# A change to a kernel

A Trainium2 kernel in Tile. Each change is traced through the code before it is run; then its result is given, and at the end why.

## The inputs

From the reference program:

~~~python
D_MODEL = 1024
BATCH = 1
SEQ = 512
DEPTH = 1
HEAD_DIM = 64
NSA_HEADS = 8
NSA_KV_GROUPS = 2
NSA_GROUP = NSA_HEADS // NSA_KV_GROUPS
NSA_WIDTH = NSA_HEADS * HEAD_DIM
NSA_KV_WIDTH = NSA_KV_GROUPS * HEAD_DIM
CMP_BLOCK = 32
CMP_STRIDE = 16
CMP_SPAN = CMP_BLOCK // CMP_STRIDE
CMP_HIDDEN = 256
SLC_BLOCK = 64
SLC_RATIO = SLC_BLOCK // CMP_STRIDE
SLC_TOPK = 16
OVERLAP_W = (1, 2, 2, 2, 1)
WINDOW = 512
WIN_QBLOCK = 128
REL_BUCKETS = 32
REL_MAX_DIST = 128
RWKV_HEADS = 8
RWKV_WIDTH = RWKV_HEADS * HEAD_DIM
LORA_W = 64
LORA_A = 64
LORA_G = 128
GN_EPS = 64e-5
D_FF = 2816
CONV_WIDTH = 3
RMS_EPS = 1e-6
NEG_INF = -1e30
FORCE = 1e9
RWKV_SIZES = (RWKV_WIDTH, RWKV_WIDTH, RWKV_WIDTH, LORA_W, LORA_A, LORA_G)
RWKV_IN_WIDTH = sum(RWKV_SIZES)
RWKV_SPLITS = tuple(np.cumsum(RWKV_SIZES)[:-1].tolist())
IN_WIDTH = sum(IN_SIZES)
IN_SPLITS = tuple(np.cumsum(IN_SIZES)[:-1].tolist())
kernel_name = 'hybrid_nsa_rwkv7_convffn'
~~~

The reference program's inputs, by name, type and shape:

~~~text
x: float32 [1, 512, 1024]
attn_norm_g: float32 [1, 1024]
w_in: float32 [1, 1024, 5144]
rel_bias: float32 [32, 8]
q_norm_g: float32 [1, 64]
k_norm_g: float32 [1, 64]
cmp_pe_k: float32 [1, 32, 64]
cmp_w1_k: float32 [1, 2048, 256]
cmp_w2_k: float32 [1, 256, 64]
cmp_pe_v: float32 [1, 32, 64]
cmp_w1_v: float32 [1, 2048, 256]
cmp_w2_v: float32 [1, 256, 64]
rwkv_mu: float32 [1, 1792]
rwkv_w0: float32 [1, 512]
rwkv_w2: float32 [1, 64, 512]
rwkv_a0: float32 [1, 512]
rwkv_a2: float32 [1, 64, 512]
rwkv_g2: float32 [1, 128, 512]
rwkv_k_k: float32 [1, 512]
rwkv_k_a: float32 [1, 512]
rwkv_r_k: float32 [1, 8, 64]
rwkv_ln_g: float32 [1, 512]
rwkv_ln_b: float32 [1, 512]
w_proj_a: float32 [1, 512, 1024]
w_proj_b: float32 [1, 512, 1024]
w_out: float32 [1, 1024, 1024]
ffn_norm_g: float32 [1, 1024]
w_up: float32 [1, 1024, 5632]
conv_w: float32 [1, 3, 5632]
conv_b: float32 [1, 5632]
w_down: float32 [1, 2816, 1024]
~~~

## The kernel

This version passes the check below. Parts that the changes do not touch are left out, as marked.

~~~python
import functools
import itertools
import math
from contextlib import ExitStack
import numpy as np
import concourse.bass as bass
import concourse.tile as tile
from concourse import mybir
from concourse._compat import with_exitstack
F32 = mybir.dt.float32
F32R = mybir.dt.float32r
I32 = mybir.dt.int32
# ... lines 13 to 15 left out
PSUM = bass.MemoryType.PSUM
DRAM = bass.MemoryType.DRAM
S = 512
D = 1024
NT = S // 128
KT = D // 128
DH = 64
H = 8
NH2 = H // 2
C = 64
NCH = S // C
# ... lines 27 to 30 left out
NEG = -1e30
# ... lines 32 to 43 left out
    _n += _cnt
NROWS = _n
NR0 = ROWS["ffn_norm_g"][0]
DBG = {}
def consts_array():
    p = np.arange(128)
    q = np.arange(128)
    ident = np.eye(128)
# ... lines 52 to 58 stand in the diff
        m = np.maximum(n, 1).astype(np.float32)
        ratio = np.log(m / np.float32(16)) / np.float32(math.log(8.0))
        large = np.minimum(16 + (ratio * np.float32(16)).astype(np.int32), 31)
        return np.where(n < 16, n, large)
    dist = 255 - np.arange(384)
    oh = np.zeros((33, dist.size), np.float32)
    ok = dist >= 0
    oh[bucket(np.maximum(dist, 0)), np.arange(dist.size)] = ok
# ... lines 67 to 69 left out
def hybrid_block(ctx: ExitStack, tc: tile.TileContext, A: dict, out: bass.AP):
    nc = tc.nc
    v, sc, te = nc.vector, nc.scalar, nc.tensor
# ... lines 73 to 78 left out
    cp = ctx.enter_context(tc.tile_pool(name="const", bufs=1))
    ps = ctx.enter_context(tc.tile_pool(name="psum", bufs=1, space=PSUM))
    hp = ctx.enter_context(tc.tile_pool(name="hT", bufs=1))
    dp = ctx.enter_context(tc.tile_pool(name="dram", bufs=1, space=DRAM))
    wp = ctx.enter_context(tc.tile_pool(name="w", bufs=1))
    def pool(name, side="left"):
        cm = tc.tile_pool(name=name, bufs=1, side=side)
# ... lines 86 to 88 left out
    def bank(tag, bufs, shape=(128, 512)):
        return ps.tile(list(shape), F32, name="ps_" + tag, tag=tag, bufs=bufs)
    def mmb():
        return bank("mm", 4)
    def pa():
        return bank("a", 2)
    def pb():
        return bank("b", 2)
    def mm(o, l, r, start, stop):
        te.matmul(o, lhsT=l, rhs=r, start=start, stop=stop)
    def mm_on(o, l, r, stop):
        te.matmul(o, lhsT=l, rhs=r, start=False, stop=stop, skip_group_check=True)
    def act(o, i, f=AF.Copy, **kw):
        sc.activation(o, i, f, **kw)
    def tt(o, a, b, op):
        v.tensor_tensor(o, a, b, op=op)
    def ts(o, a, s1, s2, op0=ALU.mult, op1=ALU.add):
# ... lines 106 to 109 left out
    def stt(o, a, s, b, op0=ALU.mult, op1=ALU.add):
        v.scalar_tensor_tensor(o, a, s, b, op0=op0, op1=op1)
    kc = cp.tile([128, 416], F32, name="kc")
    ident, mask, ones, cmask = kc[:, 0:128], kc[:, 128:256], kc[:, 256:384], kc[:, 384:416]
    prm = cp.tile([128, NROWS], F32, name="prm")
    cw = cp.tile([128, 4, 2 * NF], F32, name="cw")
    xp_cm, xp = pool("x")
    xt = xp.tile([128, NT, D], F32, name="xt")
    eps1 = xp.tile([128, 1], F32, name="eps1")
    v.memset(eps1, 1e-6)
    one = xp.tile([128, 1], F32, name="one")
# ... lines 121 to 125 left out
    for t in range(NT):
        nc.sync.dma_start(xt[:, t], x_in[128 * t:128 * t + 128])
    nc.gpsimd.affine_select(ident, warm, pattern=[[-1, 128]], compare_op=ALU.is_equal, fill=0.0, base=0,
# ... lines 129 to 131 left out
    for name in ("rwkv_mu", "rwkv_w0", "rwkv_a0", "rwkv_k_k", "rwkv_k_a", "rwkv_r_k", "rwkv_ln_g", "rwkv_ln_b"):
        r0, n = ROWS[name]
        src = A[name]
        if name == "rwkv_r_k":
            src = src.rearrange("l h d -> l (h d)")
        nc.gpsimd.dma_start(pra[r0:r0 + n], src[0].rearrange("(r p) -> r p", p=128))
    ang = cp.tile([128, 8], F32, name="ang")
# ... lines 139 to 144 left out
    def rstd(ap, n, eps=1e-6, tag=""):
        p, w = ap.shape
        m, y = (cp.tile([128, 32], F32, name=k, tag=k + tag, bufs=2)[0:p, 0:w] for k in ("rs_m", "rs_y"))
        ts(m, ap, 1.0 / n, eps)
        ts(ap.bitcast(I32), m.bitcast(I32), -0.5, float(0x5f3759df))
        for i in range(3):
            tt(y, ap, ap, ALU.mult)
            stt(y, y, -0.5, m, ALU.mult, ALU.mult)
            stt(ap, y, 1.5, ap, ALU.add, ALU.mult)
    def square_sums(ss, h, xt, t, hf):
        cs = slice(512 * hf, 512 * hf + 512)
        act(h[:, cs], xt[:, t, cs], AF.Square, accum_out=ss[:, t, hf:hf + 1])
    def pair_transposes(gcols, hh, hl, hs, pair):
        cs = slice(256 * pair, 256 * pair + 256)
        pts = [pa(), pa(), pb(), pb()]
        def part(k):
            return pts[k % 4][:, 256 * (k // 4):256 * (k // 4) + 256]
        for j in range(4):
            for k in (j, j + 4):
                for i in range(2):
                    te.transpose(part(k)[:, 128 * i:128 * i + 128], hs[2 * pair + i][:, 128 * k:128 * k + 128], ident)
        for k in range(KT):
            act(hh[:, k, cs], part(k), AF.Copy, scale=gcols[:, k:k + 1])
            stt(hl[:, k, cs], part(k), gcols[:, k:k + 1], hh[:, k, cs].bitcast(F32), ALU.mult, ALU.subtract)
    def norm_tiles(pool_):
        return (cp.tile([128, NT, 2], F32, name="ss", tag="ss"),
                [pool_.tile([128, D], F32, name="h", tag="h", bufs=NT) for _ in range(NT)])
    hh = hp.tile([128, KT, S], F32R, name="hh", tag="hh")
    hl = hp.tile([128, KT, S], F32R, name="hl", tag="hl")
# ... lines 174 to 176 left out
    def weight_tiles():
        def cols(w, o, kt=KT, eng=v):
            return w[:, o:o + 128], kt, 128, eng
        def rows(w, o, n, kt=KT, eng=v):
# ... lines 181 to 191 left out
        yield from rows(w_in, O_Q, 512, eng=[v, pool_, ("spare", pool_), v])
        yield cols(w_in, O_VC)
        yield from rows(w_in, O_KS, 256, eng=[v, ("spare", v)])
        for m in range(NGA):
            yield cols(w_in, O_GA + 128 * m)
        yield from rows(w_in, O_KW, 280, eng=pool_)
# ... lines 198 to 256 left out
    def wload():
# ... lines 258 to 261 left out
        else:
            src, kt, n, eng = nxt
# ... lines 264 to 288 left out
    def wsplit_():
        if loads:
# ... lines 291 to 303 left out
            else:
                hi = wp.tile([128, kt, n], F32R, name="whi", tag="whi", bufs=2)
# ... lines 306 to 309 left out
                lo = wp.tile([128, kt, n], F32R, name="wlo", tag="wlo", bufs=2)
            ahead.append((hi, lo))
            behind.append(lambda: eng.tensor_tensor(lo, raw, hi.bitcast(F32), op=ALU.subtract))
# ... lines 313 to 318 left out
    def split_high():
        wload()
        raw, kt, n, eng = loads.pop(0)
        hi = wp.tile([128, kt, n], F32R, name="whi", tag="whi", bufs=2)
        act(hi, raw)
        def low():
            lo = wp.tile([128, kt, n], F32R, name="wlo", tag="wlo", bufs=2)
            eng.tensor_tensor(lo, raw, hi.bitcast(F32), op=ALU.subtract)
# ... lines 327 to 341 left out
    ssx = xp.tile([128, NT], F32, name="ssx")
# ... lines 343 to 346 left out
    def rstd1(r):
        m, y, z = (xp.tile([128, 1], F32, name=k, tag=k, bufs=2) for k in ("rx_m", "rx_y", "rx_z"))
        act(y, r, AF.Sqrt, scale=1.0 / D, bias=eps1)
        ts(m, r, -0.5 / D, -0.5e-6)
        v.reciprocal(y, y)
        stt(z, y, m, y, ALU.mult, ALU.mult)
        stt(r, z, 1.5, y, ALU.add, ALU.mult)
    omm = cp.tile([128, 14], F32, name="omm")
    w0h, kah, a0h, oma = (cp.tile([128, 4], F32, name=k) for k in ("w0h", "kah", "a0h", "oma"))
    with tc.manual_schedule(engines={getattr(mybir.EngineType, e) for e in ("PE", "Activation", "DVE", "Pool")}):
        pts = [mmb() if k < 4 else pa() if k < 6 else pb() for k in range(KT)]
        for i in range(NWARM):
            mm(pts[7][:, 384:512], warm, warm, True, True)
        hi = wp.tile([128, KT, 128], F32R, name="whi", tag="whi", bufs=2)
        lo = wp.tile([128, KT, 128], F32R, name="wlo", tag="wlo", bufs=2)
        raw = loads.pop(0)[0]
        def turn(t, k):
            te.transpose(pts[k][:, 128 * t:128 * t + 128], hs[t][:, 128 * k:128 * k + 128], ident)
        for t in range(NT):
# ... lines 366 to 368 left out
            cut = (0, 128, D) if t == NT - 1 else (0, D)
            for c0, c1 in zip(cut, cut[1:]):
                ts(hs[t][:, c0:c1], xt[:, t, c0:c1], r, None)
            if t < NT - 1:
                for k in range(KT - t // 2):
                    turn(t, k)
            if t == 1:
                pt = pts[7][:, 384:512]
                te.transpose(pt[:, 0:8], pr0, ident[0:8, 0:8])
                te.transpose(pt[:, 8:8 + NR0], pra, ident[0:NR0, 0:NR0])
# ... lines 379 to 383 left out
        for i in (slice(0, 4), slice(4, 8)):
            nc.gpsimd.tensor_tensor(lo[:, i], raw[:, i], hi[:, i].bitcast(F32), op=ALU.subtract)
        late.append(nc.gpsimd.tensor_copy)
        wsplit()
        for k in range(KT):
            for t in range(NT - 1 - k // 7, NT):
                turn(t, k)
            act(hh[:, k], pts[k], AF.Copy, scale=ang[:, k:k + 1])
            stt(hl[:, k], pts[k], ang[:, k:k + 1], hh[:, k].bitcast(F32), ALU.mult, ALU.subtract)
# ... lines 393 to 396 left out
        p0 = mmb()
# ... lines 398 to 406 left out
    def run(g):
        while True:
            try:
                next(g)
            except StopIteration as e:
                return e.value
    def dense_fm_g(xh, xl, kt=KT):
        hi, lo = wnext(kt, 128)
        p = mmb()
# ... lines 416 to 423 left out
    def dense_fm(xh, xl, kt=KT):
        return run(dense_fm_g(xh, xl, kt))
    gp_cm, gp = pool("tb", "right")
    ab_cm, abp = pool("ab", "right")
    rp_cm, rp = pool("rwkv", "right")
    mp_cm, mp = pool("mixl")
    tp_cm, tp = pool("rtmp")
    AR = mp.tile([128, NH2, NCH, 2, C], F32, name="AR", tag="AR")
    AB = abp.tile([128, NCH, NH2, 2, 128], F32, name="AB")
    BKT = rp.tile([128, NCH, NH2, 2, DH], F32, name="BKT")
# ... lines 434 to 441 stand in the diff
    def t2(name, bufs=1, tag=None, dt=F32):
        return tp.tile([128, S], dt, name=name, tag=tag or name, bufs=bufs)
    wa, xw = t2("wa", tag="tv"), t2("xw", tag="vx")
    ws, xsh, xsl = (tp.tile([128, 2, S], F32R, name=k) for k in ("ws", "xsh", "xsl"))
    sc.dma_start(wa[0:64], A["rwkv_w2"][0])
    sc.dma_start(wa[64:128], A["rwkv_a2"][0])
    nc.sync.dma_start(g2, A["rwkv_g2"][0])
# ... lines 449 to 451 left out
    def shift_mix(p, m, dst):
        mu = col("rwkv_mu", m)
        act(dst, p, AF.Copy, scale=omm[:, m:m + 1])
        return lambda: stt(dst[:, 1:], p[:, :-1], mu, dst[:, 1:])
    def chunks(ap):
        return ap.rearrange("p (c t) -> p c t", t=C)
    def load_late():
        for name, (r0, n) in ROWS.items():
            if r0 >= NR0:
                r0 -= NR0
                src = A[name]
                if name.startswith("cmp_pe"):
                    src = src.rearrange("l a d -> l (a d)")
                if n == 1:
                    nc.gpsimd.dma_start(prb[r0:r0 + 1, 0:64], src)
                    nc.gpsimd.dma_start(prb[r0:r0 + 1, 64:128], src)
                else:
                    nc.gpsimd.dma_start(prb[r0:r0 + n], src[0].rearrange("(r p) -> r p", p=128))
# ... lines 470 to 473 left out
    qg8 = cp.tile([128, 1], F32, name="qg8")
    def late_params():
        pt, pu = pa(), pa()
        te.transpose(pt[:, 0:NROWS - NR0], prb, ident[0:NROWS - NR0, 0:NROWS - NR0])
        te.transpose(pu[:, 0:88], cr[:, 0], ident[0:88, 0:88])
        te.transpose(pu[:, 88:176], cr[:, 1], ident[0:88, 0:88])
# ... lines 480 to 484 left out
    def products():
        hi, lo = ahead.pop(0)
        o = mmb()
# ... lines 488 to 502 left out
    def ones_column(q):
        L[q]["ep"] = tp.tile([128, NCH, C + 1], F32, name="ep", tag="ep")
        v.memset(L[q]["ep"][:, :, 0:1], 1.0)
    def head_parts(x):
        hi, lo = (t2(k, dt=F32R) for k in ("xhi", "xlo"))
        act(hi, x)
        return hi, lo, lambda: tt(lo, x, hi.bitcast(F32), ALU.subtract)
    def head_sums(hi, lo):
        o = pa()
# ... lines 512 to 514 left out
    def low_rank(p):
        cs = slice(128 * p, 128 * p + 128)
        z = pa(), pb()
        for r in range(2):
            mm(z[r], ws[:, r, cs], xsh[:, r], True, False)
            mm(z[r], ws[:, r, cs], xsl[:, r], False, True)
        return z
    def rows_of(r):
        return slice(64 * r, 64 * r + 64), slice(64 - 64 * r, 128 - 64 * r)
    def stacked_weights():
        for r in range(2):
            i, o = rows_of(r)
            act(ws[i, r], wa[i])
            tt(ws[o, r], wa[i], ws[i, r].bitcast(F32), ALU.subtract)
    def stacked_tokens():
        for r in range(2):
# ... lines 531 to 533 left out
            for q in (i, o):
                tt(xsl[q, r], xw[i], xsh[i, r].bitcast(F32), ALU.subtract)
    def values_tok(p):
        pt = pb()
        for i in range(4):
            te.transpose(pt[:, 128 * i:128 * i + 128], L[p]["vx"][:, 128 * i:128 * i + 128], ident)
# ... lines 540 to 545 left out
    def gram(p):
        bh = L[p]["bh"]
        pt = [pb(), pa()]
        for c in range(NCH):
            for r in range(2):
                rs = slice(64 * r, 64 * r + 64)
                te.transpose(pt[r][:, 64 * c:64 * c + 64], bh[rs, c, r:r + 2].rearrange("p a t -> p (a t)"),
                             ident[rs, rs])
        banks = [[mmb(), mmb()], [mmb() if p < NH2 - 1 else pb(), pa()]]
        for c0, b in zip(range(0, NCH, 4), banks):
            for i in range(4):
                for r in range(2):
                    rs = slice(64 * r, 64 * r + 64)
                    mm(b[r][:, 128 * i:128 * i + 128], bh[rs, c0 + i, r:r + 2].rearrange("p a t -> p (a t)"),
                       AR[rs, p, c0 + i].rearrange("p a t -> p (a t)"), True, True)
        def turned():
            for r in range(2):
                act(BKT[:, :, p, r, :], pt[r].rearrange("p (c j) -> p c j", c=NCH))
        def masked():
            for c0, b in zip(range(0, NCH, 4), banks):
                for r in range(2):
                    tt(AB[:, c0:c0 + 4, p, r, :], b[r].rearrange("p (c t) -> p c t", c=4),
                       mask[:, None, :].to_broadcast([128, 4, 128]), ALU.mult)
                    yield
        return turned, masked()
    with tc.manual_schedule(engines={getattr(mybir.EngineType, e) for e in ("PE", "Activation", "DVE", "Pool")}):
# ... lines 572 to 587 left out
        mixed = shift_mix(o, 13, sg)
        mixed()
        act(sg, sg, AF.Tanh, scale=0.5)
        ts(sg, sg, 0.25, 0.25)
        for q in range(NH2 + 1):
# ... lines 593 to 623 left out
            act(cl, z[0], AF.Tanh, scale=0.5, bias=w0h[:, q:q + 1])
            aa = t2("aa")
            act(aa, z[1], AF.Tanh, scale=0.5, bias=a0h[:, q:q + 1])
# ... lines 627 to 630 left out
            act(kk, kx, AF.Square, scale=col("rwkv_k_k", q))
            v.tensor_tensor_scan(out=cl, data0=scanm.rearrange("p c t -> p (c t)"), data1=cl, initial=0.0,
                                 op0=ALU.mult, op1=ALU.add)
# ... lines 634 to 636 left out
            act(ep[:, :, 1:], chunks(cl), AF.Exp)
# ... lines 638 to 644 left out
            act(rn, rn, AF.Exp, scale=-0.5)
# ... lines 646 to 656 left out
            stt(kk, kx, col("rwkv_k_k", q), rn, ALU.mult, ALU.mult)
            mixed()
            pi = t2("pi")
            act(pi, cl, AF.Exp, scale=-1.0)
# ... lines 661 to 663 left out
            stt(AR[:, q, :, 1, :], chunks(rx), 1.0, ep[:, :, 1:], ALU.mult, ALU.mult)
            stt(AR[:, q, :, 0, :], chunks(kk), -1.0, ep[:, :, 0:C], ALU.mult, ALU.mult)
            next(masked, None)
            stt(kk, aa, 1.0, kk, ALU.add, ALU.mult)
            if q < NH2 - 1:
                ones_column(q + 1)
            bh = L[q]["bh"] = tp.tile([128, NCH, 3, C], F32, name="bh", tag="bh")
            stt(bh[:, :, 0, :], chunks(kk), 0.5, chunks(pi), ALU.mult, ALU.mult)
# ... lines 672 to 677 left out
            stt(kx, kx, 1.0, aa, ALU.mult, ALU.mult)
            stt(bh[:, :, 1, :], chunks(kx), 1.0, chunks(pi), ALU.mult, ALU.mult)
            tv = t2("tv")
            stt(tv, rx, col("rwkv_r_k", q), kx, ALU.mult, ALU.mult)
# ... lines 682 to 699 left out
    m2_cm, m2 = pool("mix2")
    sg_cm, sgp = pool("sig")
    spare = sgp.tile([128, 2, 1024], F32R, name="spare", tag="sg0")
    sg1 = sgp.tile([128, 4, S], F32, name="sg1", tag="sg1")
# ... lines 704 to 714 left out
    for k in range(31):
# ... lines 716 to 718 left out
        stt(tmv, Nn[:, k + 1:, k:k + 1].to_broadcast([128, m, n]), 1.0,
            Tn[:, k:k + 1, 0:n].to_broadcast([128, m, n]), ALU.mult, ALU.mult)
        stt(Tn[:, k + 1:, 0:n], tmv, 1.0, Tn[:, k + 1:, 0:n], ALU.mult, ALU.add)
    def dense_tok_g(n, xh, xl, kt=KT, halves=False, ends=False):
        banks = [mmb() for _ in range(NT)]
        step = 1024 // n
        tiles = [list(range(k0, min(k0 + step, kt))) for k0 in range(0, kt, step)]
        def split_end(parts):
            qs = slice(128 * NT - 128, 128 * NT)
            banks.append(pb())
            for c0, o in ((0, banks[NT - 1][:, 0:256]), (256, banks[NT][:, 0:256])):
                cs = slice(c0, c0 + 256)
                for part in range(2):
                    for ks, w in parts:
                        for i, k in enumerate(ks):
                            mm(o, xh[:, k, qs], w[part][:, i, cs], c0 > 0 and part == 0 and k == parts[0][0][0],
                               part == 1 and k == kt - 1)
                            if part == 0:
                                mm(o, xl[:, k, qs], w[0][:, i, cs], False, False)
        def passes(parts, ts_):
            for part in range(2):
                for ks, w in parts:
                    for i, k in enumerate(ks):
                        for t in ts_:
                            qs = slice(128 * t, 128 * t + 128)
                            if part == 0:
                                mm(banks[t][:, 0:n], xh[:, k, qs], w[0][:, i], k == 0, False)
                                mm(banks[t][:, 0:n], xl[:, k, qs], w[0][:, i], False, False)
                            else:
                                mm(banks[t][:, 0:n], xh[:, k, qs], w[1][:, i], False, k == kt - 1)
                    if len(ts_) > 1:
                        yield
        for j, ks in enumerate(tiles[:-2]):
            parts = [(ks, wnext(len(ks), n))]
            for ts_ in ([range(2), range(2, NT)] if halves and j == 0 else [range(NT)]):
                yield from passes(parts, ts_)
        last = [(ks, wnext(len(ks), n)) for ks in tiles[-2:]]
        for t in range(NT):
            if ends and t == NT - 1:
# ... lines 758 to 760 left out
            if t < NT - 1:
                yield
        return banks
    def dense_tok(*a, **kw):
        return run(dense_tok_g(*a, **kw))
    QK = m2.tile([128, 4096], F32, name="QK", tag="QK")
    qn = QK[:, 0:2048].rearrange("p (t c) -> p t c", t=NT)
    kn = QK[:, 2048:3072].rearrange("p (t b c) -> p t b c", t=NT, b=2)
    Dc = QK[:, 3072:4096].rearrange("p (a g t) -> p a g t", a=2, g=2)
    vt = m2.tile([128, NT, 2, 128], F32, name="vt")
# ... lines 771 to 777 stand in the diff
        for g in range(2):
            for r in range(2):
                act(Dc[64 * r:64 * r + 64, a, g, :], p[64 * g:64 * g + 64, r::2])
    windows(0, kcp)
    urgent.append(1)
    bq = dense_tok(512, hh, hl, halves=True)
    for t in range(NT):
        act(qn[:, t], bq[t])
        for h in range(H):
# ... lines 787 to 790 left out
    nc.gpsimd.memset(rbx[32:33], NEG)
    sc.dma_start(rbx[0:32], A["rel_bias"])
    sc.dma_start(oh, A["onehot"])
    pt = pa()
# ... lines 795 to 797 left out
    for i in range(2):
        vb = QK[64 * i:64 * i + 8, 2560:2752]
        act(vb, pt[64 * i:64 * i + 8, 0:192])
        sc.dma_start(vd.rearrange("h (i m) -> h i m", m=385)[:, :, 192 * i:192 * i + 192],
                     vb[:, None, :].to_broadcast([8, 16, 192]))
    def kv_proj(b, n):
        bkv = yield from dense_tok_g(n, hh, hl)
        for t in range(NT):
# ... lines 806 to 809 left out
            if b == 1:
                act(gts[:, t], bkv[t][:, 256:280], AF.Tanh, scale=0.5)
        if b == 1:
            norm_keys(1)
    def norm_keys(b):
        rstd(kss[:, b].rearrange("p t h -> p (t h)"), DH)
        for t in range(NT):
            nc.gpsimd.tensor_tensor(heads(kn[:, t, b]), heads(kn[:, t, b]),
                                    kss[:, b, t, :, None].to_broadcast([128, 2, DH]), op=ALU.mult)
    run(kv_proj(0, 256))
    sg0 = sgp.tile([128, 4, S], F32, name="sg0", tag="sg0")
# ... lines 821 to 829 left out
    def half(g, b):
        return slice(64 * g + 32 * b, 64 * g + 32 * b + 32)
    def below(q0):
        ptr = [pa(), pb()]
# ... lines 834 to 842 left out
    def left(q0):
        ptr = [pa(), pb()]
# ... lines 845 to 855 left out
    with tc.manual_schedule(engines={mybir.EngineType.PE, mybir.EngineType.Pool, mybir.EngineType.SP}):
        for m in range(NGA):
            act(siga[m], dense_fm(hh, hl), AF.Tanh, scale=0.5)
# ... lines 859 to 867 left out
        for t in range(NT):
            nc.gpsimd.tensor_tensor(heads(qn[:, t]), heads(qn[:, t]), qss[:, t, :, None].to_broadcast([128, 8, DH]),
# ... lines 870 to 874 left out
    kg = col("k_norm_g")
    vcb = kc[:, 128:384].rearrange("p (b d) -> p b d", d=DH)
    def compress():
        Rk = [[w.rearrange("p (j g n) -> p j g n", j=8, g=2) for w in ws]
              for ws in ((sg0[:, 1], sg0[:, 3]), (sg0[:, 2], sg1[:, 0]))]
        for a, s_ in enumerate("kv"):
# ... lines 881 to 883 left out
            for g in range(2):
                dv = Dc[:, a, g].rearrange("p (n j) -> p j n", j=8)
                for jh in range(2):
                    tt(Rk[a][jh][:, :, g, 0:31], dv[:, :, jh:31 + jh],
                       prm[:, r0 + 8 * jh:r0 + 8 * jh + 8, None].to_broadcast([128, 8, 31]), ALU.add)
# ... lines 889 to 892 left out
        kcs = cp.tile([32, 2], F32, name="kcs")
        yield
        hx = mmb()[:, 0:256]
# ... lines 896 to 908 left out
        act(hid, hid, AF.Tanh, scale=math.sqrt(2.0 / math.pi))
        stt(hid, hid, 1.0, hx, ALU.add, ALU.mult)
        yield
        pt = mmb()
        for m in range(2):
            te.transpose(pt[:, 128 * m:128 * m + 128], hid[:, 128 * m:128 * m + 128], ident)
        act(hidT.rearrange("p m a n -> p (m a n)"), pt[:, 0:256])
        yield
        kc_ps = mmb()
# ... lines 918 to 920 left out
        nc.gpsimd.memset(vcb, 0.0)
        for g in range(2):
            for e in range(2):
                bs = slice(64 * g + 32 * e, 64 * g + 32 * e + 32)
                for m in range(2):
                    mm(kc_ps[bs, 128:192], hidT[:, m, 1, 32 * g:32 * g + 32], cw2[:, 1, m], m == 0, m == 1)
        for g in range(2):
            for e in range(2):
                bs = slice(64 * g + 32 * e, 64 * g + 32 * e + 32)
                act(vcb[bs, 2 * g + e], kc_ps[bs, 128:192], AF.Copy, scale=0.5)
        for g in range(2):
            act(kcd[:, g, 0], kc_ps[0:32, 64 * g:64 * g + 64], AF.Copy, scale=0.5)
            act(kcd[:, g, 1], kcd[:, g, 0], AF.Square, accum_out=kcs[:, g:g + 1])
        rstd(kcs, DH)
        for g in range(2):
            ts(kcd[:, g, 1], kcd[:, g, 0], kcs[:, g:g + 1], None)
            ts(kcd[:, g, 0], kcd[:, g, 0], kcs[:, g:g + 1], None)
        yield
        pt = mmb()
# ... lines 940 to 947 stand in the diff
        v.tensor_reduce(n1, Ys, axis=AX.X, op=ALU.add)
        ts(n1, n1, -1.0 / DH, None)
        tt(Ys, Ys, bc, ALU.add)
        sq = tp.tile([128, H, DH], F32, name="sq", tag="o", bufs=2)
        act(sq, Ys, AF.Square)
        v.tensor_reduce(n1, sq, axis=AX.X, op=ALU.add)
        rstd(n1, DH, 64e-5, "g")
        tt(Ys, Ys, bc, ALU.mult)
        yield
        qs = slice(C * c0, C * c0 + 128)
        pt = pa()
        gg = pb()
        o = tp.tile([128, NH2, 128], F32, name="o", tag="o", bufs=2)
        for p in range(NH2):
            ps_ = slice(128 * p, 128 * p + 128)
            te.transpose(pt[:, ps_], Ys[:, 2 * p:2 * p + 2].rearrange("p h d -> p (h d)"), ident)
            mm(gg[:, ps_], g2[:, ps_], sg[:, qs], True, True)
        for p in range(NH2):
            act(o[:, p], pt[:, 128 * p:128 * p + 128], AF.Identity, scale=col("rwkv_ln_g", p),
                bias=col("rwkv_ln_b", p))
        tt(o, o, BO[:, :, qs], ALU.add)
        tt(BO[:, :, qs], o, gg.rearrange("p (a t) -> p a t", a=NH2), ALU.mult)
    def fill_chain():
# ... lines 971 to 976 left out
        ts(gts, gts, 0.25, 0.25)
        yield
        for m in range(NGA, KT):
            next(cp_, None)
            act(siga[m], (yield from dense_fm_g(hh, hl)), AF.Tanh, scale=0.5)
            yield
        assert next(cp_, 0) == 0
        for m in range(NGB):
            act(tb[m], (yield from dense_fm_g(hh, hl)), AF.Tanh, scale=0.5)
            yield
# ... lines 987 to 1003 stand in the diff
    def x_own(c, X, ps_=range(NH2)):
        for p in ps_:
            for r in range(2):
                o = hsl(1 - r)
                mm(X[hsl(r), 64 * p:64 * p + 64], AB[o, c, p, r, 0:64], UV[o, c, p, r, :], p == 0,
                   c == 0 and p == NH2 - 1)
    with tc.manual_schedule(engines={mybir.EngineType.PE, mybir.EngineType.SP}):
# ... lines 1011 to 1014 left out
        for c in range(NCH):
            Y = pa()
# ... lines 1017 to 1023 left out
            Xs = tp.tile([128, NH2, DH], F32, name="Xs", tag="Xs", bufs=2)
# ... lines 1025 to 1027 left out
            if c < NCH - 1:
                X = pb()
            for p in range(NH2):
                for r in range(2):
                    mm(U[hsl(r), 64 * p:64 * p + 64], AB[hsl(r), c, p, r, 0:64], Xs[hsl(r), p], True, True)
                if c < NCH - 1:
# ... lines 1034 to 1037 left out
            if c < NCH - 1:
                Mp = pa()
# ... lines 1040 to 1042 left out
                M1 = tp.tile([128, NH2, DH], F32, name="M", tag="M", bufs=2)
                mpv = Mp[:, 0:256].rearrange("p (a d) -> p a d", d=DH)
                pc = PC[:, :, c:c + 1].to_broadcast([128, NH2, DH])
                if M0 is None:
                    tt(M1, mpv, pc, ALU.mult)
                else:
                    tt(M1, M0, mpv, ALU.add)
                    tt(M1, M1, pc, ALU.mult)
# ... lines 1051 to 1054 left out
            if c % 2 == 0:
                Ys = tp.tile([128, H, DH], F32, name="Ys", tag="Ys", bufs=2)
            for r in range(2):
                act(Ys[hsl(c % 2), r::2, :], Y[hsl(1 - r), 0:256].rearrange("p (h d) -> p h d", d=DH))
            if c % 2 == 1:
                gn = group_norm(c - 1, Ys)
                if c < NCH - 1:
                    next(gn)
            M0 = M1
# ... lines 1064 to 1071 stand in the diff
            next(fill, None)
            if gn is not None and c % 2 == 0:
                run(gn)
                gn = None
    close(rp_cm)
    qk_cm, qk = pool("qk", "right")
    qst = qk.tile([128, H, S], F32R, name="qst")
    KH = qk.tile([128, 2, 2, S], F32R, name="KH")
    KL = qk.tile([128, 2, 2, S], F32R, name="KL")
    def queries(p):
        pt = pa()
        for t in range(NT):
            te.transpose(pt[:, 128 * t:128 * t + 128], qn[:, t, 128 * p:128 * p + 128], ident)
        for r in range(2):
            i, o = slice(64 * r, 64 * r + 64), slice(64 - 64 * r, 128 - 64 * r)
            act(qst[i, 2 * p + r], pt[i], AF.Copy, scale=qg8[i])
            stt(qst[o, 2 * p + r], pt[i], qg8[i], qst[i, 2 * p + r].bitcast(F32), ALU.mult, ALU.subtract)
    def keys(b):
        pt = pb()
        for t in range(NT):
            te.transpose(pt[:, 128 * t:128 * t + 128], kn[:, t, b], ident)
        for g in range(2):
            i = slice(64 * g, 64 * g + 64)
            act(KH[i, b, g], pt[i], AF.Copy, scale=kg[i])
            stt(KL[i, b, g], pt[i], kg[i], KH[i, b, g].bitcast(F32), ALU.mult, ALU.subtract)
        for g in range(2):
            i, o = slice(64 * g, 64 * g + 64), slice(64 - 64 * g, 128 - 64 * g)
# ... lines 1099 to 1103 left out
    def ob_parts(t, behind=None):
        qs = slice(128 * t, 128 * t + 128)
        act(obT[:, 0, :, qs], BO[:, :, qs])
        low = v.tensor_tensor(obT[:, 1, :, qs], BO[:, :, qs], obT[:, 0, :, qs].bitcast(F32), op=ALU.subtract)
# ... lines 1108 to 1110 left out
    with tc.manual_schedule(engines=KTS):
        obT = mp.tile([128, 2, NH2, S], F32R, name="obT", tag="AR")
# ... lines 1113 to 1115 left out
        for t in range(NT - 1):
            ob_parts(t)
        next(fill, None)
        queries(1)
        keys(1)
        next(fill, None)
        queries(2)
        next(fill, None)
# ... lines 1124 to 1143 stand in the diff
        hi, lo = wnext(kt, 128)
        p = db[nd[0] % 2]
        nd[0] += 1
        for k in range(kt):
            mm(p, hi[:, k], xh[:, k], k == 0, False)
            yield
            mm(p, hi[:, k], xl[:, k], False, False)
            yield
# ... lines 1152 to 1156 left out
    def fillers():
        for m in range(KT):
            if m + NGB < KT:
                act(tb[m + NGB], (yield from dense_steps(hh, hl, KT)), AF.Tanh, scale=0.5)
                yield
            stt(tb[m], tb[m], 1.0, (yield from dense_steps(obT[:, 0], obT[:, 1], NH2)), ALU.add, ALU.mult)
# ... lines 1163 to 1167 left out
    oaT = m2.tile([128, 2, NH2, S], F32R, name="oaT", tag="QK")
    ev = [0]
    Ps, PTk, maxima = {}, {}, []
    PTs = hp.tile([128, 8, S], F32, name="PTs", tag="hh")
    Pb = [at.tile([128, 4 * S], F32, name="P0"), gp.tile([128, 4 * S], F32, name="P1", tag="BO")]
    P23 = hp.tile([128, 2, 4 * S], F32, name="P23", tag="hl")
    Pb += [P23[:, 0], P23[:, 1]]
    def evac(pt):
        PT = PTs[:, ev[0] % 8]
        if ev[0] % 2 == 0 or ev[0] in (3, 15, 27):
            act(PT, pt)
        else:
            v.tensor_copy(PT, pt)
# ... lines 1181 to 1218 stand in the diff
        N = 128 * (qt + 1)
        R = 4 * len(bs)
        P = Pb[units.index(u) % 4][:, 0:R * N].rearrange("p (r n) -> p r n", n=N)
        nm = at.tile([128, 8], F32, name="nm", tag="nm", bufs=2)
        sm = at.tile([128, 8], F32, name="sm", tag="sm", bufs=2)
        per = 4 // (qt + 1)
        nb = R // per
        both = len(bs)
        for i0 in range(0, R, per):
            sp = pa()
            rows = []
            for x in range(0, per, both):
                j = (i0 + x) // both
                h, o = 4 * g + j, sp[:, N * x:N * (x + both)]
                mm(o, qst[:, h, qs], KH[:, bs[0]:bs[-1] + 1, g, 0:N], True, False)
                mm(o, qst[:, h, qs], KL[:, bs[0]:bs[-1] + 1, g, 0:N], False, True)
                rows += [(4 * y + j, h, o[:, N * y:N * y + N]) for y in range(both)]
            for i, h, o in rows:
                maxima.append(v.tensor_tensor_reduce(
                    out=P[:, i], in0=o, in1=BT[:, h, 384 - 128 * qt:512],
                    scale=-1.0, scalar=-NEG, op0=ALU.add, op1=ALU.min, accum_out=nm[:, i:i + 1]))
                act(P[:, i], P[:, i], AF.Exp, scale=-1.0, bias=nm[:, i:i + 1], accum_out=sm[:, i:i + 1])
# ... lines 1241 to 1246 left out
    def scale(u):
        qt, g, bs = u
# ... lines 1249 to 1251 left out
        for x, b in enumerate(bs):
            tt(sm[:, 4 * x:4 * x + 4], sm[:, 4 * x:4 * x + 4], gts[:, qt, 12 * g + 1 + b:12 * g + 12:3], ALU.mult)
        for i in range(R):
            if i % 2 if u in quarters else i % 4 == 3:
                act(P[:, i], P[:, i], AF.Copy, scale=sm[:, i:i + 1])
# ... lines 1257 to 1263 left out
    def quarter_values(u):
        qt, g, bs = u
        N = 128 * (qt + 1)
        Ps.pop(u)
        if not Oq:
            Oq.extend([Ob, tb3, pb(), pb()])
        T = quarters[u].rearrange("p (b a r n) -> p b r a n", b=2, a=2, n=N)
        def out(i, r):
            return Oq[i][64 * r:64 * r + 64, 64 * g:64 * g + 64].rearrange("p (a n) -> p a n", a=2)
        for b in bs:
            for j in range(N // 32):
                for r in range(2):
                    for i in range(4):
# ... lines 1277 to 1287 stand in the diff
                ov = Oq[i][:, 0:128].rearrange("p (a n) -> p a n", n=32)
                act(oaT[:, 0, :, qs], ov)
                tt(oaT[:, 1, :, qs], ov, oaT[:, 0, :, qs].bitcast(F32), ALU.subtract)
    def turns(u):
        qt, g, bs = u
        P, _ = Ps.pop(u)
        PTk[u] = []
        for x in range(len(bs)):
            for k in range(qt + 1):
                j = len(PTk[u])
                pt = pb() if j < 2 else tb3 if j == 2 else Ob if u == units[0] else db[nd[0] % 2]
                for i in range(4):
                    te.transpose(pt[:, 128 * i:128 * i + 128], P[:, 4 * x + i, 128 * k:128 * k + 128], ident)
                PTk[u].append((bs[x], k, evac(pt)))
    def values(u):
        qt, g, bs = u
        qs = slice(128 * qt, 128 * qt + 128)
        O = Ob[:, 256 * g:256 * g + 256]
        PT = PTk.pop(u)
        for b, k, T in PT:
            for r in range(2):
# ... lines 1309 to 1318 stand in the diff
            act(oaT[:, 0, 2 * g:2 * g + 2, qs], ov)
            tt(oaT[:, 1, 2 * g:2 * g + 2, qs], ov, oaT[:, 0, 2 * g:2 * g + 2, qs].bitcast(F32), ALU.subtract)
    units = [(qt, g, (b,)) for qt in (3, 2) for g in range(2) for b in range(2)]
    units += [(qt, g, (0, 1)) for qt in (1, 0) for g in range(2)]
    PTq = PTs.rearrange("p a s -> p (a s)")
    quarters.update({units[10]: PTq[:, 2048:3072], units[11]: PTq[:, 3072:4096]})
# ... lines 1325 to 1331 stand in the diff
        for i, u in enumerate(units):
            if u not in quarters:
                turns(u)
            if i in (4, 8, 9):
                compressed_t({4: 2, 8: 1, 9: 0}[i])
            if i < 4:
                replicas(i)
            if i < 8:
                mid = [lambda: None, functools.partial(scale, units[i + 1])]
                if i == 0:
                    mid.insert(1, functools.partial(compressed_t, 3))
                scores(units[i + 2], nfill[i], mid)
            elif i == 8:
                scores(units[10], nfill[i], [lambda: None, functools.partial(scale, units[9])])
                scale(units[10])
            elif i == 9:
                scores(units[11], nfill[i], [functools.partial(quarter_turns, units[10], (0, 1))])
                scale(units[11])
# ... lines 1350 to 1356 stand in the diff
                values(u)
            quarter_turns(units[11], (0, 1) if i == 9 else ())
        filler(100)
    hold.clear()
    lows()
    dbg("oaT", oaT.bitcast(F32))
    close(at_cm)
# ... lines 1364 to 1367 left out
    mTl = me.tile([128, KT, S], F32R, name="mTl")
    mTh = mp.tile([128, KT, S], F32R, name="mTh", tag="AR")
    for m in range(KT):
        cs = slice(128 * m, 128 * m + 128)
        pA = dense_fm(oaT[:, 0], oaT[:, 1], 4)
        ta = me.tile([128, S], F32, name="ta", tag="ta", bufs=2)
        stt(ta, siga[m], 1.0, pA, ALU.add, ALU.mult)
        tt(ta, ta, tb[m], ALU.add)
        act(mTh[:, m], ta)
        tt(mTl[:, m], ta, mTh[:, m].bitcast(F32), ALU.subtract)
# ... lines 1378 to 1380 left out
    hh = h2p.tile([128, KT, S], F32R, name="hh2")
    hl = h2p.tile([128, KT, S], F32R, name="hl2")
# ... lines 1383 to 1385 left out
    x1 = xr.tile([128, NT, D], F32, name="x1")
# ... lines 1387 to 1391 left out
    x1d = dp.tile([2, 128, NT, 512], F32, name="x1d")
    ssr = ntp.tile([128, NT], F32, name="ssr")
    gn2 = cols("ffn_norm_g")
    def add(t, hf, bank_):
        cs = slice(512 * hf, 512 * hf + 512)
        tt(x1[:, t, cs], x1[:, t, cs], bank_, ALU.add)
# ... lines 1398 to 1401 left out
    def norm2(pair):
        t = 2 * pair
        r = ssr[:, t:t + 2]
        tt(r, ss[:, t:t + 2, 0], ss[:, t:t + 2, 1], ALU.add)
        rstd(r, D)
        act(hs[t], x1[:, t], AF.Copy, scale=r[:, 0:1])
        ts(hs[t + 1], x1[:, t + 1], r[:, 1:2], None)
    bo = dense_tok(512, mTh, mTl)
    for t in range(NT):
        add(t, 0, bo[t])
    for i in range(KT // 2):
        raw = loads.pop(0)[0]
        act(Wh[:, 2 * i:2 * i + 2], raw)
        tt(Wl[:, 2 * i:2 * i + 2], raw, Wh[:, 2 * i:2 * i + 2].bitcast(F32), ALU.subtract)
# ... lines 1416 to 1419 left out
    with tc.manual_schedule(engines=KTS):
        for t in range(NT):
            qs = slice(128 * t, 128 * t + 128)
            p = mmb()
            for w in (Wh, Wl):
                for k in range(KT):
                    mm(p, mTh[:, k, qs], w[:, k], w is Wh and k == 0, w is Wl and k == KT - 1)
                    if w is Wh:
                        mm(p, mTl[:, k, qs], w[:, k], False, False)
            add(t, 1, p)
# ... lines 1430 to 1434 left out
        lead = [mmb(), mmb()]
        tiles = [ahead.pop(0) for _ in range(2)]
        for pair in range(2):
            cs = slice(256 * pair, 256 * pair + 256)
            if pair:
                pair_transposes(gn2, hh, hl, hs, 1)
            for k in range(KT):
                for (hi, _), p in zip(tiles, lead):
                    mm(p[:, cs], hi[:, k], hh[:, k, cs], pair == 0 and k == 0, False)
                    mm(p[:, cs], hi[:, k], hl[:, k, cs], False, False)
            for (_, lo), p in zip(tiles, lead):
                for k in range(KT):
                    mm(p[:, cs], lo[:, k], hh[:, k, cs], False, pair == 1 and k == KT - 1)
# ... lines 1448 to 1461 left out
    def conv(p, f, c):
        act(c, p, AF.Identity, scale=cw[:, 2, f:f + 1], bias=cw[:, 3, f:f + 1])
        stt(c[:, 1:], p[:, :-1], cw[:, 1, f:f + 1], c[:, 1:])
        stt(c[:, 2:], p[:, :-2], cw[:, 0, f:f + 1], c[:, 2:])
# ... lines 1466 to 1471 left out
    def token_sums():
        for kh in range(2):
            def total(o, K, i):
                ks, ns = slice(4 * K + 2 * kh, 4 * K + 2 * kh + 2), slice(256 * i, 256 * i + 256)
                tt(o, hh[:, ks, ns].bitcast(F32), hl[:, ks, ns].bitcast(F32), ALU.add)
# ... lines 1477 to 1479 left out
            tt(y, y, x, ALU.subtract)
            yield
            total(z, 0, 0)
            tt(x, z, x, ALU.subtract)
            stt(z, y, -1.0, z, ALU.mult, ALU.subtract)
            yield
            total(w, 1, 0)
            stt(w, w, -1.0, z, ALU.mult, ALU.subtract)
            for j, o in enumerate((y, z, x, w)):
                hi, lo = sum_parts(j, kh)
                act(hi, o)
                tt(lo, o, hi.bitcast(F32), ALU.subtract)
                if j % 2:
                    yield
    def moving(j, k):
        if j < 0:
            K, i = {-1: (0, 0), -2: (1, 0), -3: (1, 1)}[j]
            ns = slice(256 * i, 256 * i + 256)
# ... lines 1498 to 1500 left out
    def halves(hi, lo, x):
        act(hi, x)
        tt(lo, x, hi.bitcast(F32), ALU.subtract)
    def two_quarters():
        return [wp.tile([128, 2, 4, 128], F32R, name=k, tag=k, bufs=2) for k in ("whi", "wlo")]
# ... lines 1506 to 1527 left out
        more = loads[0][3] == "quarters"
# ... lines 1529 to 1572 left out
    for js, last, froms in (((1, 5, 6), (1, 6, 5), ((1, 0, 0), (5, 0, 1), (6, 1, 1))),
                            ((7, 3), (7, 3), ((7, 0, 1), (3, 1, 1))), ((2, 4), (2, 4), ((2, 1, 0),))):
        for c, n in CH:
            items += [(j, c, n) for j in (last if c + n == NFH else js)]
            at = {q[0]: k for k, q in enumerate(items) if q[1] == c}
# ... lines 1578 to 1670 left out
        two = quartered() if n_ in QUARTERED else lead if n_ == 0 else None
# ... lines 1672 to 1705 left out
    def add_out(t, hf, x, cs=slice(0, 512), queue=None):
# ... lines 1707 to 1710 left out
    def product(k):
# ... lines 1712 to 1716 left out
        for i in range(2):
            qs = slice(128 * i, 128 * i + 128)
# ... lines 1719 to 1807 left out
~~~

## The check

Each version is built for the chip and then run in the instruction-level simulator with its race detector on. The run must end, and the outputs must be finite and agree with the reference within bounds. A version can fail by a data race, a semaphore race, a deadlock, NaN or inf, wrong values, a read of memory that it has not written, or a refusal by the build. The simulator fills memory that was never written with NaN and refuses most reads of bytes that still belong to an earlier tile. Tile gives a tile its slot at its first write; tiles of one tag take their slots in the order in which the code first writes them, while other ready work may be reordered; a deadlock over slots is found when the kernel is built. The race detector takes semaphore waits and drains, with what follows from them, as order. Queue order serves between TensorE's matmuls and transposes, except in the row-tile case below; on another engine it does not order a compute instruction's write after an earlier compute instruction's read, whatever the distance. It also counts as data races, when nothing orders them, two engines on one PSUM bank and 32-partition quadrant, reads included; two matmuls from different row tiles of one tiling mode into one bank and quadrant; and two Pool instructions in which different Q7 cores both read or both write the same 16 partitions, the cores being counted from each operand's start partition. A wait on an engine's compute instruction covers its earlier compute instructions. Most reads of SBUF or PSUM bytes last written under another tensor's name are refused, padding included.

## Change 1, to the kernel above

~~~diff
--- before.py
+++ after.py
@@ -52,7 +52,7 @@
     s, t = p[:, None] % C, q[None, :] % C
     mask = np.where(q[None, :] < C, s < t, s <= t)
     ones = (p[:, None] // DH) == (q[None, :] // DH)
-    cmask = p[:, None] >= np.arange(32)[None, :] * 16 + 31
+    cmask = p[:, None] % 32 >= np.arange(32)[None, :] * 16 + 31
     return np.concatenate([ident, mask, ones, cmask], axis=1).astype(np.float32)
 def onehot_array():
     def bucket(n):
@@ -434,8 +434,8 @@
     UV = rp.tile([128, NCH, NH2, 2, DH], F32, name="UV")
     BO = gp.tile([128, 4, S], F32, name="BO", tag="BO")
     PC = rp.tile([128, NH2, NCH], F32, name="PC")
-    sg = gp.tile([128, S], F32, name="sg", tag="sg")
-    g2 = gp.tile([128, 512], F32, name="g2", tag="g2")
+    sg2 = gp.tile([128, 1024], F32, name="sg2", tag="sg")
+    sg, g2 = sg2[:, 0:512], sg2[:, 512:1024]
     scanm = tp.tile([128, NCH, C], F32, name="scanm")
     v.memset(scanm, 1.0)
     v.memset(scanm[:, :, 0:1], 0.0)
@@ -771,7 +771,7 @@
     gts = m2.tile([128, NT, 24], F32, name="gts")
     qss = m2.tile([128, NT, 8], F32, name="qss")
     kss = m2.tile([128, 2, NT, 2], F32, name="kss")
-    KC = m2.tile([128, 2, 2, 32], F32R, name="KC")
+    KC = m2.tile([128, 2, 32], F32, name="KC")
     def heads(ap):
         return ap.rearrange("p (h d) -> p h d", d=DH)
     def windows(a, p):
@@ -940,8 +940,7 @@
         for g in range(2):
             te.transpose(pt[:, 32 * g:32 * g + 32], kcd[:, g].rearrange("p a d -> p (a d)"), ident[0:32, 0:32])
         ptv = pt[:, 0:64].rearrange("p (g n) -> p g n", g=2)
-        act(KC[:, :, 0], ptv, AF.Copy, scale=kg)
-        stt(KC[:, :, 1], ptv, kg, KC[:, :, 0].bitcast(F32), ALU.mult, ALU.subtract)
+        act(KC, ptv, AF.Copy, scale=kg)
     def group_norm(c0, Ys):
         n1 = tp.tile([128, H], F32, name="n1", tag="n1", bufs=2)
         bc = n1[:, :, None].to_broadcast([128, H, DH])
@@ -987,17 +986,36 @@
     ABf = AB.rearrange("p c a r t -> p (c a r t)")
     BT = ABf[:, 0:H * S].rearrange("p (h n) -> p h n", h=H)
     tb = [ABf[:, S * (H + m):S * (H + m) + S] for m in range(KT)]
-    BC = cp.tile([128, 2, 2, 2, 56], F32, name="BC")
+    BB = cp.tile([128, 2, 62], F32, name="BB")
+    GG = cp.tile([128, 4, NT, 2], F32, name="GG")
+    CT = cp.tile([128, 2, 128], F32, name="CT")
+    nc.gpsimd.memset(BB[:, :, 37:62], NEG)
     def bias_rows(a):
         o = 127 - 16 * a
         nc.sync.dma_start(BT[16 * a:16 * a + 16, :, 256:512],
                           vd[:, 0:16 * 384].rearrange("h (i m) -> i h m", m=384)[:, :, o:o + 256])
-    def bias_compressed():
-        nc.gpsimd.memset(BC.rearrange("p j g e n -> p (j g e) n")[:, :, 31:56], NEG)
+    def compressed_tables():
+        pt = mmb()
+        bt = BT.rearrange("p (g j e) n -> p g e j n", g=2, j=2)
+        gt = gts.rearrange("p q (g j e x) -> p g e x q j", g=2, j=2, e=2)
+        for r in range(4):
+            rows = slice(32 * r, 32 * r + 32)
+            for i in range(4):
+                at_ = slice(32 * i, 32 * i + 32)
+                mm(pt[rows, 8 * i:8 * i + 8].rearrange("p (q j) -> p q j", j=2), ident[:, at_],
+                   gt[:, r // 2, r % 2, 0], True, True)
+            mm(pt[rows, 32:66].rearrange("p (j n) -> p j n", j=2), ident[:, 0:32],
+               bt[:, r // 2, r % 2, :, 255:512:16], True, True)
+        act(GG.rearrange("p i q j -> p (i q j)"), pt[:, 0:32])
+        bb = pt[:, 32:66].rearrange("p (j n) -> p j n", j=2)
+        act(BB[:, :, 20:37], bb)
+        act(BB[:, :, 0:20], bb[:, :, 0:1].to_broadcast([128, 2, 20]))
+    def compressed_scores():
+        Z = [mmb(), mmb()]
         for j in range(2):
-            src = BT.rearrange("p (g j e) n -> p j g e n", g=2, j=2)[:, j]
-            v.tensor_copy(BC[:, j, :, :, 0:15], src[:, :, :, 256:257].to_broadcast([128, 2, 2, 15]))
-            v.tensor_copy(BC[:, j, :, :, 15:31], src[:, :, :, 271:512:16])
+            for r in range(4):
+                mm(Z[j][32 * r:32 * r + 32], KC[:, r // 2], qst[:, 4 * (r // 2) + 2 * j + r % 2].bitcast(F32), True, True)
+            v.transpose(SC[:, j], Z[j])
     fill = fill_chain()
     def hsl(r, n=64):
         return slice(64 * r, 64 * r + n)
@@ -1064,8 +1082,6 @@
             if 4 <= c < 6:
                 for a in range(4 * c - 16, 4 * c - 12):
                     bias_rows(a)
-            if c == NCH - 2:
-                bias_compressed()
             if c == NCH - 1:
                 for h0 in range(0, H, 4):
                     act(BT[:, h0:h0 + 4, 0:256], BT[:, h0:h0 + 4, 256:257].to_broadcast([128, 4, 256]))
@@ -1124,20 +1140,19 @@
         queries(3)
         next(fill, None)
         next(fill, None)
+        compressed_tables()
         run(gn)
+        SC = gp.tile([128, 2, 512], F32, name="SC", tag="sg")
+        compressed_scores()
         for _ in fill:
             pass
     close(tp_cm)
-    sC2 = gp.tile([128, 512], F32, name="sC2", tag="sg").rearrange("p (a h n) -> p a h n", a=2, n=32)
     at_cm, at = pool("att")
     Vr = at.tile([128, 4, 2, 128], F32, name="Vr")
-    sq = gp.tile([128, 384], F32, name="sq", tag="g2")
-    sCq, vcr = sq[:, 0:256], sq[:, 256:384].rearrange("p (g d) -> p g d", g=2)
+    CTs = [SC[:, :, 384:512], CT, CT, CT]
     def replicas(i):
         for q in range(4):
             nc.gpsimd.dma_start(Vr[32 * i:32 * i + 32, q], vt[32 * q:32 * q + 32, 0])
-        for g in range(2):
-            nc.gpsimd.dma_start(vcr[32 * i:32 * i + 32, g], vcb[64 * g:64 * g + 32, 2 * g])
     Ob, db, tb3 = mmb(), [mmb(), mmb()], mmb()
     nd = [0]
     def dense_steps(xh, xl, kt):
@@ -1181,38 +1196,26 @@
         ev[0] += 1
         return PT
     def compressed(qt):
-        qs = slice(128 * qt, 128 * qt + 128)
-        pc = (Ob if qt == NT - 1 else pa()).rearrange("p (j g e a n) -> p j g e a n", j=2, g=2, e=2, a=2)
-        for h in range(H):
-            g, j, e = h // 4, h // 2 % 2, h % 2
-            mm(pc[:, j, g, e], qst[:, h, qs], KC[:, g], True, True)
-        sC = sC2[:, qt % 2]
-        mx = at.tile([128, H], F32, name="mx", tag="mx", bufs=2)
-        pcs = pc.rearrange("p j g e a n -> p (j g e) a n")
-        tt(sC, pcs[:, :, 0], BC.rearrange("p j g e n -> p (j g e) n")[:, :, 24 - 8 * qt:56 - 8 * qt], ALU.add)
-        tt(sC, sC, pcs[:, :, 1], ALU.add)
-        if qt == NT - 1:
-            yield
+        cs = slice(128 * qt, 128 * qt + 128)
+        sC = SC[:, :, cs].rearrange("p j (i n) -> p j i n", n=32)
+        mx = at.tile([128, 2, 4], F32, name="mx", tag="mx", bufs=2)
+        bc = mx[:, :, :, None].to_broadcast([128, 2, 4, 32])
+        for i in range(4):
+            o = 30 - 8 * qt - 2 * i
+            tt(sC[:, :, i], sC[:, :, i], BB[:, :, o:o + 32], ALU.add)
         v.tensor_reduce(mx, sC, axis=AX.X, op=ALU.max)
-        tt(sC, sC, mx[:, :, None].to_broadcast([128, H, 32]), ALU.subtract)
-        act(sC, sC, AF.Exp)
+        tt(sC, sC, bc, ALU.subtract)
+        act(SC[:, :, cs], SC[:, :, cs], AF.Exp)
         if qt == 0:
-            tt(sC, sC, cmask[:, None, :].to_broadcast([128, H, 32]), ALU.mult)
+            tt(sC[:, :, 0], sC[:, :, 0], cmask[:, None, :].to_broadcast([128, 2, 32]), ALU.mult)
         v.tensor_reduce(mx, sC, axis=AX.X, op=ALU.add)
         ts(mx, mx, 1e-30, None, op0=ALU.max)
         v.reciprocal(mx, mx)
-        mxv = mx.rearrange("p (j g e) -> p j g e", j=2, g=2)
-        tt(mxv, mxv, gts[:, qt].rearrange("p (g j e x) -> p j g e x", g=2, j=2, e=2)[:, :, :, :, 0], ALU.mult)
-        tt(sC, sC, mx[:, :, None].to_broadcast([128, H, 32]), ALU.mult)
+        tt(mx, mx, GG[:, :, qt].rearrange("p i j -> p j i"), ALU.mult)
+        tt(sC, sC, bc, ALU.mult)
     def compressed_t(qt):
-        sC = sC2[:, qt % 2]
-        if qt == 0:
-            v.transpose(sCq, sC.rearrange("p h n -> p (h n)"))
-            return
-        pt = tb3 if qt == NT - 1 else db[nd[0] % 2] if qt == 2 else pa()
         for j in range(2):
-            te.transpose(pt[:, 128 * j:128 * j + 128], sC[:, 4 * j:4 * j + 4].rearrange("p h n -> p (h n)"), ident)
-        act(sC.rearrange("p h n -> p (h n)"), pt[:, 0:256])
+            v.transpose(CTs[qt][:, j], SC[:, j, 128 * qt:128 * qt + 128])
     def scores(u, n, mid=()):
         qt, g, bs = u
         qs = slice(128 * qt, 128 * qt + 128)
@@ -1277,11 +1280,10 @@
                         qi = slice(32 * i, 32 * i + 32)
                         mm(out(i, r), Vr[qi, j, b, 64 * g:64 * g + 64], T[qi, b, r, :, 32 * j:32 * j + 32],
                            b + j == 0, False)
-        sv = sCq.rearrange("p (j g e n) -> p g e j n", j=2, g=2, e=2)
-        for r in range(2):
-            for i in range(4):
-                qi = slice(32 * i, 32 * i + 32)
-                mm(out(i, r), vcr[qi, g], sv[qi, g, r], False, True)
+        for i in range(4):
+            for r in range(2):
+                ke = slice(64 * g + 32 * r, 64 * g + 32 * r + 32)
+                mm(out(i, r), vcb[ke, 2 * g + r], CTs[0][ke, :, 32 * i:32 * i + 32], False, True)
         if g == 1:
             for i in range(4):
                 qs = slice(32 * i, 32 * i + 32)
@@ -1309,10 +1311,10 @@
                 mm(O[64 * r:64 * r + 64].rearrange("p (a q) -> p a q", a=2), vt[:, k, b, 64 * g:64 * g + 64],
                    T.rearrange("p (h q) -> p h q", h=4)[:, r::2, :], b == 0 and k == 0, b == 1 and k == qt and len(bs) == 1)
         if bs[0] == 0:
-            sCT = sC2[:, qt % 2].rearrange("p h n -> p (h n)")
+            sCT = CTs[qt]
             for j in range(2):
                 for e in range(2):
-                    mm(O[64 * e:64 * e + 64, 128 * j:128 * j + 128], vcb[:, 2 * g + e], sCT[:, 128 * j:128 * j + 128],
+                    mm(O[64 * e:64 * e + 64, 128 * j:128 * j + 128], vcb[:, 2 * g + e], sCT[:, j],
                        False, j == 1 and len(bs) == 2)
         if bs[-1] == 1:
             ov = O.rearrange("p (a q) -> p a q", a=2)
@@ -1325,7 +1327,7 @@
     nfill = [5, 5, 6, 6, 7, 8, 10, 10, 10, 9, 9, 6]
     hold.append(None)
     with tc.manual_schedule(engines=KTS):
-        run(compressed(3))
+        compressed(3)
         scores(units[0], 12, [lambda: None, functools.partial(ob_parts, NT - 1, maxima)])
         scale(units[0])
         scores(units[1], 12)
@@ -1350,7 +1352,7 @@
             else:
                 filler(nfill[i])
             if i in (1, 5, 7):
-                run(compressed({1: 2, 5: 1, 7: 0}[i]))
+                compressed({1: 2, 5: 1, 7: 0}[i])
             if u in quarters:
                 quarter_values(u)
             else:
~~~

### Trace

1. The hunks, in the diff's order.
- `cmask` now uses `p % 32`.
- `sg` and `g2` become halves of one tile `sg2` [128,1024], tag "sg".
- `KC` becomes [128,2,32] F32, written by one `act`; the low part is dropped.
- `BC` gives way to `BB`, `GG`, `CT`. `compressed_tables` (one `mmb()`) and `compressed_scores` (two `mmb()`, `v.transpose` into `SC`) are new.
- The call to `bias_compressed` goes.
- The two new calls surround `run(gn)`; `SC` [128,2,512] takes tag "sg"; `sC2`, `sq`, `vcr` and its DMAs go; `CTs` is new.
- `compressed` and `compressed_t` work on `SC`, without PSUM.
- `quarter_values` and `values` read `vcb` and `CTs`.
- `compressed` is called directly.

2. Score layout. `kcd[:, g]` holds the normalised key twice, so `KC[:, g]` is [128,32] with K in both halves. `qst[:, h]` holds the high part in one half and the low part in the other, so the contraction over 128 partitions gives K·(hi+lo). Trip r=0, j=0 uses head 0; r=1, j=1 uses head 0+2+1=3; r=3, j=1 uses head 4+2+1=7. Each output is 32 partitions × 512 fp32, one bank, at partition 32r. Both operands are F32 after the bitcast. `v.transpose` turns 32×32 blocks, so `SC[32r+t, j, 32b+n]` is the score of query 32b+t against key n.

3. Bias index. The old code put column 271+16k at `BC[15+k]` and read `BC[24-8qt+n]`, which is column 415-128qt+16n on row p=32i+t. By `bias_rows`, `BT[16a+i', 256+c]` depends on column minus row, so row t needs column 415-128qt+16n-32i. New: `BB[20+k]` is column 255+16k, k=0..16, and index 30-8qt-2i+n gives 255+16(10-8qt-2i+n), the same number. The offset runs from 0 (qt=3, i=3) to 30 (qt=0, i=0), ending at 62, the width of `BB`. Index 37 means column 527, a future key for every t≤31, so NEG is right. Indices up to 20 take column 255, a broadcast of column 256, distance at least 127 and the last bucket. The printed `act` on `BT[:, h0:h0 + 4, 0:256]` at c=NCH-1 writes column 255 before the call.

4. Gates and PSUM bits in `compressed_tables`. `pt[32r+t, 8i+2q+j]` selects `gts[32i+t, q]` for head 4g+2j+e with g=r//2, e=r%2, as in step 2. Every matmul starts its own group with all 128 rows; nothing accumulates, so cleared bits do no harm. Columns 0:66 are written on all four quadrants before the three `act` reads. `ts(gts, gts, 0.25, 0.25)` is traced earlier in `fill`. `BB` is covered by 0:20, 20:37 and the memset 37:62.

5. Tag "sg". Does `SC` wait for ever on `sg2`? The last readers of `sg` and `g2` are the `gg` matmuls of `group_norm`, traced in `run(gn)` before `compressed_scores()`. The VectorE transposes write `SC` after those `gg` matmuls, which depend on nothing from `compressed_scores()`, so no cycle forms. The three `mmb()` tiles are read and released in their own functions; the remaining `fill` steps are partly left out. `qst` heads 6 and 7 come from `queries(3)`, printed earlier.

6. Softmax. `mx` is [128,2,4] and `GG[:, :, qt]` rearranged is [128,2,4]. The mask is needed only for queries below 31. At qt=0, i=0 the column is t≥16n+31, true only at t=31, n=0, as before. For i≥1 key 0 is valid. The `Exp` covers exactly `cs`.

7. In-place transpose at qt=3. `CTs[3]` is `CT`, and `CTs[0]` is `SC[:, :, 384:512]`, so no call has source equal to destination. The qt=3 columns were last read by `compressed_t(3)` at i=0, long before i=9. `CT` is read by `values` at i=0 and 2, rewritten at i=4, read at i=4 and 6, rewritten at i=8, read at i=8 and 9. Each rewrite follows the traced readers, and Tile orders them. After the transpose, partition 32r+n holds key n of head group r and column 32i+t the query. `vcb[:, 2g+e]` is nonzero only on partitions 64g+32e onward for 32, so `values` picks the right head.

8. The last matmuls of `quarter_values`. `out(i, r)` lies in bank `Oq[i]`, partitions 64r to 64r+63. The earlier matmuls use `Vr[qi]` and `T[qi]`, so row tile 32i always writes bank i: that is why four banks exist. The old closing matmul kept this with `vcr[qi]` and `sv[qi]`. The new one takes operands from `ke`, 32 rows starting at 64g+32r, with the same 32×64 tile shape.
- g=0, i=0: r=0 uses row tile 0, as before; r=1 uses row tile 32 into bank 0, partitions 64:128, which row tile 0 wrote.
- g=0, i=1, r=0: row tile 0 into bank 1, written by row tile 32.
- g=0, i=3, r=1: row tile 32 into bank 3, partitions 64:128, written by row tile 96 in the last matmul of the b/j loop, a few instructions earlier.
- g=1: row tiles 64 and 96 meet the same mismatch in most banks.

9. Does a semaphore wait separate these writes? The Trainium skill, "PSUM — Partial Sum Buffer", states that different row tiles must not access one bank at once, that software has to synchronise them, and that a collision raises an error or gives wrong sums. Tile gives two TensorE instructions queue order only, which does not serve across row tiles. The new matmul's inputs come from the GpSimd memset and `act` writes of `vcb` and from `compressed_t(0)`, traced at i=9. That transpose precedes `quarter_turns(units[10], (0, 1))` in trace order, so a wait on it cannot follow from the `Vr` matmuls, which consume `T` later. No printed line between the b/j loop and the closing loop makes TensorE wait on anything downstream of those matmuls. The pair of writes into one bank and quadrant is unordered.

10. Removed waits and space. The `vcr` DMAs and the PSUM evacuations in `compressed_t` wrote only tiles that are gone. `BB`, `GG`, `CT` take 496+128+1024 bytes against 1792 for `BC`; tag "sg" at 4096 bytes replaces two tags of 2048; `KC` halves. No growth arises.

11. Weighing. Indices, masks, first writes and slots close in steps 2 to 7. The build should accept the operands, though the PSUM-source `v.transpose` and the strided fp32 matmuls carry a small risk of refusal. The fault of steps 8 and 9 follows from fixed partitions and banks, on every schedule, first at i=10 in `quarter_values(units[10])`. The forecast is a data race between matmuls of different row tiles in one PSUM bank and quadrant.

Verdict before the run: it fails with a data race (chance of passing: 14 in 100).

### Result

The version failed with a data race.

~~~text
PsumBankConflict: PSUM bank conflict (core 0): PE WRITE(ps_mm_3471) and the earlier PE WRITE(ps_mm_3471) both use PSUM bank 2, partitions 64-95, and nothing orders them: the earlier instruction is PE instruction #2388 and engine PE is only synchronized with PE instructions through #2318. PSUM collision: two Tensor Engine matmuls from different row tiles (stationary operands at SBUF partitions 0 and 32, tiling mode 32x64) write the same PSUM bank quadrant (partitions 64-127 and 64-127) without ordering. The PE array runs different row tiles of one tiling mode concurrently; on trn2 this is NRT error 1004 (PSUM_COLLISION) at 4 or more fp32 columns per matmul and silently wrong sums at 1-2 columns.
Prior Instruction I-4519 :  PE Matmult out=[dt.float32@ps_mm_3471_set+32768:[[512, 64], [1, 64]]] in=[dt.float32@PTs_3476_set+2784:[[4096, 32], [256, 2], [1, 32]], dt.float32@Vr_3470_set+896:[[1024, 32], [1, 64]]] start_tensor_calc=False stop_tensor_calc=False tile_size=(32, 64) tile_position=(0, 64) 
Current Instruction I-4524 :  PE Matmult out=[dt.float32@ps_mm_3471_set+32768:[[512, 64], [1, 64]]] in=[dt.float32@SC_3439_set+33152:[[1024, 32], [512, 2], [1, 32]], dt.float32@kc_69_set+13504:[[416, 32], [1, 64]]] start_tensor_calc=False stop_tensor_calc=True tile_size=(32, 64) tile_position=(32, 64) 
~~~

## Trying a fix

Steps 8 and 9 found it, at g=0, i=0, r=1: I-4519 reads `Vr` from partition 0 (offset 896), I-4524 `vcb` from partition 32 (13504 = 32·416+192), both into `ps_mm_3471`, partitions 64-127. The closing matmul must leave the 32-row mode; full-height `vcb` is zero elsewhere.

~~~diff
--- before.py
+++ after.py
@@ -1283,6 +1283,5 @@
         for i in range(4):
             for r in range(2):
-                ke = slice(64 * g + 32 * r, 64 * g + 32 * r + 32)
-                mm(out(i, r), vcb[ke, 2 * g + r], CTs[0][ke, :, 32 * i:32 * i + 32], False, True)
+                mm(out(i, r), vcb[:, 2 * g + r], CTs[0][:, :, 32 * i:32 * i + 32], False, True)
         if g == 1:
             for i in range(4):
~~~

All 128 rows take part, so the closing matmuls have one row tile, and no two row tiles of one tiling mode share a bank. `vcb[:, 2 * g + r]` is zero outside its 32 rows and `CTs[0]` is finite throughout, so the sums stay the same, as in `values`. No tile or byte is added. The risks are a check on the change of tiling mode inside one accumulation, or a later fault hidden until now. Chance of passing: 85 in 100.

The patched version passed the check.

The run confirms that full-height operands clear the reported pair and that the values stay in bounds; the patched version was not run on a chip. It cures the fault and keeps all of the change, giving up the chance that closing matmuls on different 32-row tiles overlap. No other printed place needs mending. "The closing matmul must leave the 32-row mode" is too strong: operands starting at 32i, or a semaphore wait, would serve too.

## Why change 1 failed

The deciding rule stands in the check and in the Trainium skill, "PSUM — Partial Sum Buffer": two matmuls from different row tiles of one tiling mode may not write one PSUM bank and quadrant at once, and software has to order them. Before the change no wait was needed, because `vcr[qi, g]` and `sv[qi, g, r]` kept each bank `Oq[i]` on row tile 32i. A chip would be harmed: each matmul writes 64 fp32 columns, above the 4 from which that page reports error 1004.

The trace in hindsight. Steps 8 and 9 decided it, and they hold. Step 3 recounts correctly: index 37 is column 527, and the largest index read is 61. Step 5 rested partly on left-out `fill` lines, and step 3 on the left-out lines ahead of the printed write of `vd`, for the bias values. The patched version keeps the PSUM-source `v.transpose` and the strided fp32 matmuls, so its pass settles step 11's doubt of a build refusal, and it bears out the values of steps 2 to 7 in the simulator.

To carry over. When a change moves the start partition of the operands of a matmul with fewer than 128 rows, list for each PSUM bank and quadrant which row tiles write it. A second row tile of the same tiling mode needs another bank or quadrant, or a semaphore wait or an explicit drain, since TensorE queue order does not cover it.
